# A change to a kernel

A Trainium2 kernel in raw Bass. Each change is traced through the code before it is run; then its result is given, and at the end why.

## The inputs

From the reference program:

~~~python
D_MODEL = 1024
BATCH = 1
SEQ = 512
DEPTH = 2
GRID_W = 64
CTX_LEN = 256
HEAD_DIM = 64
N_MIXERS = 4
GROUP_HEADS = D_MODEL // (N_MIXERS * HEAD_DIM)
GROUP_WIDTH = GROUP_HEADS * HEAD_DIM
KV_HEADS = GROUP_HEADS // 2
KV_WIDTH = KV_HEADS * HEAD_DIM
Q_BLOCK = 128
WINDOW = 128
ROPE_THETA = 10000.0
GLA_DK = HEAD_DIM // 2
GLA_KW = GROUP_HEADS * GLA_DK
GLA_GATE_RANK = 16
GLA_GATE_TAU = 16.0
GLA_CHUNK = 64
MLSTM_CHUNK = 64
D_FF = 4 * D_MODEL
N_MOD = 6
EPS = 1e-6
NEG = -1e30
IN_SPLITS = (GROUP_WIDTH, KV_WIDTH, KV_WIDTH,
             GROUP_WIDTH, KV_WIDTH, KV_WIDTH,
             GLA_KW, GLA_KW, GROUP_WIDTH, GROUP_WIDTH, 2 * GLA_GATE_RANK,
             GROUP_WIDTH, GROUP_WIDTH, GROUP_WIDTH, GROUP_WIDTH,
             2 * GROUP_HEADS, 2 * GROUP_HEADS)
IN_WIDTH = sum(IN_SPLITS)
kernel_name = 'hybrid_parallel_heads_dit_block'
_drawn_inputs = setup_inputs
def setup_inputs(seed: int = 0) -> dict:
    key = jax.random.key(seed)
    ks = jax.random.split(key, 24)
    f32 = jnp.float32
    nrm = lambda k, shape, s: jax.random.normal(k, shape, f32) * s
    D = D_MODEL
    return {
        'x': nrm(ks[0], (BATCH, SEQ, D), 1.0),
        'c': nrm(ks[1], (BATCH, D), 1.0),
        'ctx': nrm(ks[2], (BATCH, CTX_LEN, D), 1.0),
        'c_ctx': nrm(ks[3], (D,), 1.0),
        'w_mod': nrm(ks[4], (DEPTH, D, N_MOD * D), 0.5 * D ** -0.5),
        'b_mod': nrm(ks[5], (DEPTH, N_MOD * D), 0.02),
        'g_norm1': 1.0 + nrm(ks[6], (DEPTH, D), 0.02),
        'g_norm2': 1.0 + nrm(ks[7], (DEPTH, D), 0.02),
        'w_in': nrm(ks[8], (DEPTH, D, IN_WIDTH), D ** -0.5),
        'g_q_a': 1.0 + nrm(ks[9], (DEPTH, HEAD_DIM), 0.02),
        'g_k_a': 1.0 + nrm(ks[10], (DEPTH, HEAD_DIM), 0.02),
        'g_q_b': 1.0 + nrm(ks[11], (DEPTH, HEAD_DIM), 0.02),
        'g_k_b': 1.0 + nrm(ks[12], (DEPTH, HEAD_DIM), 0.02),
        'sink_b': nrm(ks[13], (DEPTH, GROUP_HEADS), 0.5),
        'w_gla_gate': nrm(ks[14], (DEPTH, 2, GLA_GATE_RANK, GLA_KW), GLA_GATE_RANK ** -0.5),
        'b_gla_gate': nrm(ks[15], (DEPTH, 2, GLA_KW), 0.1),
        'g_gla_out': 1.0 + nrm(ks[16], (DEPTH, HEAD_DIM), 0.02),
        'b_mlstm_i': nrm(ks[17], (DEPTH, 2, GROUP_HEADS), 0.1),
        'b_mlstm_f': 3.0 + nrm(ks[18], (DEPTH, 2, GROUP_HEADS), 0.5),
        'g_mlstm_out': 1.0 + nrm(ks[19], (DEPTH, HEAD_DIM), 0.02),
        'w_out': nrm(ks[20], (DEPTH, D, D), D ** -0.5),
        'w_mlp1': nrm(ks[21], (DEPTH, D, D_FF), D ** -0.5),
        'w_mlp2': nrm(ks[22], (DEPTH, D_FF, D), D_FF ** -0.5),
    }
def setup_inputs(seed=0):
    import zlib
    import numpy as np
    out = dict(_drawn_inputs(seed))
    spreads = {}
    factors = {'g_norm1': 6.718,
     'g_norm2': 4.381,
     'g_q_a': 8.0,
     'g_k_a': 8.0,
     'g_q_b': 8.0,
     'g_k_b': 8.0,
     'sink_b': 8.0,
     'b_gla_gate': 8.0,
     'g_gla_out': 8.0,
     'b_mlstm_i': 64.0,
     'g_mlstm_out': 64.0}
    for name, (base, spread) in spreads.items():
        noise = np.random.default_rng([zlib.crc32(name.encode()), seed]).standard_normal(out[name].shape)
        drawn = base * np.exp(spread * noise) if base else spread * noise
        out[name] = __import__('jax').numpy.asarray(drawn.astype(out[name].dtype))
    for name, factor in factors.items():
        out[name] = (out[name] * factor).astype(out[name].dtype)
    return out
~~~

## The kernel

This version passes the check below. Parts that the changes do not touch are left out, as marked.

~~~python
import numpy as np
import concourse.bass as bass
from concourse import mybir
F32 = mybir.dt.float32
F32R = mybir.dt.float32r
BF16 = mybir.dt.bfloat16
U8 = mybir.dt.uint8
ALU = mybir.AluOpType
ACT = mybir.ActivationFunctionType
AX_X = mybir.AxisListType.X
P = 128
D_MODEL = 1024
# ... lines 13 to 18 left out
KD = D_MODEL // P
TILES = T // P
LAT_TILES = SEQ // P
# ... lines 22 to 28 left out
WC = 256
MOD_SLOTS = N_MOD * D_MODEL // WC
IN_SLOTS = 12
OUT_SLOTS = D_MODEL // WC
QUARTERS = 4
BLOCKS = 4
PROJ = IN_SLOTS + OUT_SLOTS
LAYER_SLOTS = PROJ + QUARTERS * 2 * BLOCKS
PHASES = 14
FIRST_MODS = 8
# ... lines 39 to 41 left out
IN_MODS = len(MOD_AT)
OUT_MODS = (8, 0)
Q_MODS = 2
# ... lines 45 to 63 left out
C_IDENT, C_BLOCK, C_SWAP = 0, P, 2 * P
# ... lines 65 to 83 left out
class Tally:
    def __init__(self):
        self.n = 0
        self.term = None
    def add(self, k=1):
        self.n += k
        return self.at(0)
    def at(self, back):
        v = self.n + back
        return v if self.term is None else self.term + v
    def enter(self, i, per):
        self.start, self.per = self.n, per
        if i is not None:
            self.term = i * per
    def leave(self, times):
        assert self.n - self.start == self.per, (self.n, self.start, self.per)
        self.n = self.start + self.per * times
        self.term = None
def build(nc, x_in, ctx_in, w_big, w_mod, vecs, consts, gla_gate, rows, out):
    def place(name, off, shape, dt=F32):
        return nc.alloc_sbuf_tensor_at(name, [P] + list(shape), dt, offset=off)
    base = (nc.sbuf_base + 63) // 64 * 64
    cur = [base]
    def keep(name, shape, dt=F32):
        size = int(np.prod(shape)) * {F32: 4, F32R: 4, BF16: 2, U8: 1}[dt]
        off = cur[0]
# ... lines 110 to 152 left out
    block = cst[:, C_BLOCK:C_BLOCK + P]
# ... lines 154 to 159 left out
    TB = T * 4
    RH = cur[0]
    RS = RH + KD * TB
    RU = RS + KD * TB
    RV = RU + 16 * TB
# ... lines 165 to 173 left out
    first_mod = [place(f"first_mod{j}", a, [KD, WC]) for j, a in enumerate(first_at)]
# ... lines 175 to 197 left out
    HALF = T // 2
    OPB = 4 * HALF * 4
    op_at = (RU + KD * TB, RU + KD * TB + 2 * OPB, RV + OPB)
# ... lines 201 to 206 stand in the diff
    sqa = [hid[:, 2 * i:2 * i + 2, 0:HALF] for i in range(2)]
    raw_m = place("raw_m", RS, [KD, WC])
# ... lines 209 to 250 left out
    ps = nc.alloc_psum_tensor("ps", [P, 4096], F32)
    x_keep = nc.dram_tensor("x_keep", (P, KD * T), F32).ap()
# ... lines 253 to 258 stand in the diff
        return ps[:, 2048:4096].rearrange("p (h c) -> p h c", h=4)[:, :, 0:nt * P]
    def pair(g, a=0, n=1024):
        return bank(2 * (g % 2), a, n)
    S = {}
    def sem(name):
        if name not in S:
            S[name] = nc.alloc_semaphore(name)
        return S[name]
# ... lines 267 to 276 left out
    MLP_MODS = FIRST_MODS + IN_MODS + OUT_MODS[0]
    MODS_1 = MLP_MODS + QUARTERS * Q_MODS
# ... lines 279 to 282 left out
    def chunk(t, c_):
        return wide(t)[:, :, 256 * c_:256 * c_ + 256]
# ... lines 285 to 291 stand in the diff
        h = n_q(l) // 2
        return [(0, th * h, (th + 1) * h)]
# ... lines 294 to 325 left out
    def slot_done(w):
        l = min(w // PROJ, 1)
        s_ = w - PROJ * l
        return l * (2 * PROJ - 1 + 2 * PHASES * QUARTERS) + 2 * (s_ + 1) - (1 if s_ >= 1 else 0)
# ... lines 330 to 350 left out
        at = level_half(bb[d], l, li, d)[:, :, h - 1 if d == 0 else 0]
        return bc(at, h)
    blk = nc.Block()
    with blk:
        @blk.sync
        def _(sp):
# ... lines 357 to 359 left out
            for j in range(TILES):
                src = x_in[cols(j), :] if j < LAT_TILES else ctx_in[cols(j - LAT_TILES), :]
                sp.dma_start(xin[j][:], src).then_inc(sem(f"tile_landed{j}"), 16)
            mods = Tally()
            los, sums, wts = Tally(), Tally(), Tally()
            def load_mod(idx, to=raw[1]):
                if mods.term is not None or mods.n > 0:
                    sp.wait_ge(sem("mod_summed"), mods.at(0))
                sp.dma_start(to[:], idx).then_inc(sem("mod_landed"), 16)
                mods.add()
            def load_w(idx, w):
                if w == PROJ:
                    sp.wait_ge(sem("mw_lo"), 2 * PHASES * (QUARTERS - 1) + 24)
# ... lines 373 to 380 left out
            def load_row(i):
# ... lines 382 to 384 left out
                sp.dma_start(row_w, w_mod[MODS_1 + i // 2][:, at:at + D_MODEL]).then_inc(sem("row_landed"), 16)
            def load_block(name, i, part):
                b = ("11", "12", "21", "22").index(name)
                n = PROJ + part * BLOCKS + b
# ... lines 389 to 402 stand in the diff
            load_w(wslot(1), 1)
            sp.wait_ge(sem("cs_ready"), 1)
            sp.dma_start(cs_row.rearrange("o (k p) -> p (o k)", p=P), cs[:, :, 0],
                         allow_slow_non_contiguous=True).then_inc(sem("row_landed"), 16)
            load_mod(mslot(FIRST_MODS + 1))
            for l in range(DEPTH):
# ... lines 409 to 443 left out
                sp.wait_ge(sem("big_done"), slot_done(w0 + IN_SLOTS))
                load_block("21", 0, 0)
                load_block("22", 0, 0)
                load_mod(mslot(out_mod(l, 2)))
                load_mod(mslot(out_mod(l, 3)))
                sp.wait_ge(sem("lo_ready"), PROJ)
                load_block("11", 0, 0)
                for k in range(4, OUT_MODS[0]):
                    load_mod(mslot(out_mod(l, k)))
# ... lines 453 to 491 stand in the diff
                sp.dma_start(row_c, cs_row.to_broadcast([P, D_MODEL])).then_inc(sem("row_landed"), 16)
                load_row(0)
                load_w(wslot(LAYER_SLOTS + 1), PROJ + 1)
                sp.wait_ge(sem("x_done"), 8 + 14 * QUARTERS)
# ... lines 496 to 501 left out
        def _(gp):
            def low(n, r, raw_r=0):
                gp.wait_ge(sem("hi_ready"), n)
                nc.gpsimd.tensor_tensor(w_lo[r][:], raw[raw_r][:], w_hi[r][:].bitcast(F32),
                                        ALU.subtract).then_inc(sem("lo_ready"), 1)
# ... lines 507 to 570 left out
        def _(act):
            big = Tally()
# ... lines 573 to 582 left out
                    act.wait_ge(sem("big_done"), i * 16 + slot_done(w - 2))
# ... lines 584 to 586 left out
                        act.wait_ge(sem("big_done"), slot_done(PROJ - 1) + 2 * PHASES * QUARTERS - 2 * (PROJ + 1 - w))
                    elif w >= 2:
                        act.wait_ge(sem("big_done"), slot_done(w - 2))
# ... lines 590 to 595 left out
            own = Tally()
# ... lines 597 to 640 left out
                        ins.then_inc(sem("op_hi"), 1)
# ... lines 642 to 685 left out
            def gla_step(l, q):
# ... lines 687 to 701 left out
                def widest(hf):
# ... lines 703 to 705 left out
                    for a in range(2):
                        r = slice(64 * a, 64 * a + 64)
                        t0 = 64 - 64 * a
                        dst = sacc[r, :, j0 * P:(j0 + nt) * P].rearrange("p h (t c) -> p h t c", c=P)
                        src = heads_of(nt)[r].rearrange("p h (t c) -> p h t c", c=P)
# ... lines 711 to 803 left out
                            act.wait_ge(sem("big_done"), big.at(0))
# ... lines 805 to 814 left out
            def attention(l):
# ... lines 816 to 819 left out
                act.wait_ge(sem("big_done"), big.at(0))
                def probs(u, hb):
                    m, j, p = pairs[u]
                    lo, _, _ = key_span(m, j)
# ... lines 824 to 828 left out
                def evac(u):
                    m, j, _ = pairs[u]
# ... lines 831 to 902 left out
            def plain_quarter(n_t, w0, i, last):
# ... lines 904 to 907 left out
                for s in range(QW1 + QW2):
                    for m in range(2):
                        g = 2 * s + m
                        big.add()
                        if s < QW1:
                            act.wait_ge(sem("big_done"), big.at(0))
# ... lines 914 to 923 left out
            landed_n, sums, tsum, hev, xd = Tally(), Tally(), Tally(), Tally(), Tally()
            landed_n.n = 16
            def high_w(P_, c_):
                p, r, part = P_ % 7, P_ % 2, P_ // 7
                if p in (0, 1, 6):
                    name = {0: "11", 1: "12", 6: "22"}[p]
                    act.wait_ge(tile_landed(name), landed_n.at(16 * (part + 1)))
                    src = chunk(mlp_raw[name], c_)
                else:
                    act.wait_ge(sem("mw_sum"), sums.at(8 * part + {2: (3, 4), 3: (5, 7), 4: (1, 2), 5: (6, 8)}[p][c_]))
                    src = chunk(w_sum[r], c_) if p in (2, 3) else chunk(mlp_raw[{4: "11", 5: "12"}[p]], c_)
                act.wait_ge(sem("big_done"), big.at(2 * (P_ - 2) + c_ + 1))
                nc.scalar.activation(chunk(w_hi[r], c_), src, ACT.Copy).then_inc(sem("mw_hi"), 1)
            def mlp_quarter(l, n_t, first, last, norm_next=False):
# ... lines 938 to 950 stand in the diff
                            act.wait_ge(sem("hid_sq"), T_("hsq").at({0: 2, 1: 8, 5: 4}[p]))
# ... lines 952 to 959 stand in the diff
                    if P_ in (0, 2, 3):
                        act.wait_ge(sem("big_done"), big.at(2 * P_ + c_ + 1))
                        nc.scalar.activation(at, banks_of(P_, c_, h), ACT.Copy).then_inc(sem("kept"), 1)
                    elif P_ in (1, 4, 5, 6):
                        if P_ == 6:
                            act.wait_ge(sem("big_done"), big.at(2 * P_ + c_ + 1))
                        else:
                            act.wait_ge(sem("hid_ev"), hev.at(2 * PAST_SUMS.index(P_) + c_ + 1))
# ... lines 968 to 970 left out
                def square_x(P_, c_):
                    nh, th = LAST_OF_X[P_]
                    act.wait_ge(sem("x_done"), xd.at(2 * (P_ - 7) + c_ + 1))
# ... lines 974 to 980 stand in the diff
                                         ACT.Square).then_inc(sem("sq_ready"), 1)
                    sq[th] += 1
                for P_ in range(PHASES):
                    if P_ + 1 < PHASES or not last:
                        high_w(P_ + 1, 1)
                    past_sums(P_ - 1, 1)
                    done = 8 if P_ == 10 else P_ - 1
# ... lines 988 to 996 stand in the diff
                    past_sums(P_, 0)
                if norm_next:
                    split_hi(PROJ)
                    square_x(13, 0)
                    nc.scalar.activation(tbl[:, 0:1], eps[:], ACT.Ln)
                    rstd(slice(HALF, T), bank(5, 0, HALF))
# ... lines 1003 to 1006 left out
            for l in range(DEPTH):
# ... lines 1008 to 1021 left out
                for s in range(OUT_SLOTS):
# ... lines 1023 to 1025 left out
                    elif s == 2 and l == 0:
                        act.wait_ge(sem("big_done"), slot_done(w0 + IN_SLOTS + 2))
# ... lines 1028 to 1032 left out
                if l == DEPTH - 1:
                    norm(l, 2, n_t, x_total, split=MLP_1 + 1)
                    with act.Fori(0, QUARTERS - 1) as i:
                        big.enter(i, 16)
                        T_("sq2").enter(i, 8)
                        plain_quarter(n_t, MLP_1, i, False)
                    big.leave(QUARTERS - 1)
                    T_("sq2").leave(QUARTERS - 1)
                    plain_quarter(n_t, MLP_1 + 8 * (QUARTERS - 1), None, True)
# ... lines 1042 to 1048 stand in the diff
                        if t is not own:
# ... lines 1050 to 1055 stand in the diff
                    mlp_quarter(l, n_t, False, False)
                    counted()
                for t, per in looped:
                    t.leave(QUARTERS - 2)
                mlp_quarter(l, n_t, False, True, True)
                counted()
                x_total += 14 * QUARTERS
        @blk.vector
        def _(dve):
# ... lines 1065 to 1067 left out
            big = Tally()
            own = Tally()
            def step(ins):
                ins.then_inc(sem("dve_step"), 1)
                dve.wait_ge(sem("dve_step"), own.add())
# ... lines 1073 to 1192 left out
            def tokens(l, s, m):
                g = group_of(s, m)
                dve.wait_ge(sem("big_done"), big.at(0))
                j0, n = token_tiles(l, s, m)
                src = pair(g, 0, n * 256).rearrange("p (j c) -> p j c", j=n)
# ... lines 1198 to 1202 left out
                elif s == VD_SLOT:
                    dst = vd1[:, j0:j0 + n, :, 0:64]
                    src = pair(g, 0, n * 256).rearrange("p (j h c) -> p j h c", j=n, h=4)
# ... lines 1206 to 1208 left out
            def gla_step(l, q):
# ... lines 1210 to 1224 left out
                elif q == 13:
# ... lines 1226 to 1228 left out
                    for d in range(2):
                        v.tensor_copy(dex[:, d, :], ends[d])
                        last = v.tensor_tensor(ex[:, d, :].rearrange("p (j t) -> p j t", t=P), bc(ends[d], P),
# ... lines 1232 to 1343 left out
            def mlstm_gates(l, part):
# ... lines 1345 to 1368 left out
                elif part in (2, 3):
                    if part == 2:
                        step(v.tensor_tensor(r1[R, :], gates[R, :], gates[F, :], ALU.subtract))
                    for s in range(TILES // 2 * (part - 2), TILES // 2 * (part - 1)):
# ... lines 1373 to 1380 left out
                        if s < TILES - 1:
                            for d in range(2):
# ... lines 1383 to 1386 left out
                                last = v.tensor_tensor(mp[r, jn:jn + 1], gates[f, e:e + 1], gates[r, e:e + 1], ALU.add)
# ... lines 1388 to 1420 left out
            def attention(l):
# ... lines 1422 to 1425 left out
                def maxima(u, hb):
                    m, j, p = pairs[u]
                    lo, _, _ = key_span(m, j)
# ... lines 1429 to 1451 left out
                def sums(jj):
                    m, _, _ = pairs[2 * jj]
# ... lines 1454 to 1459 left out
                def tile_out(jj):
                    m, j, _ = pairs[2 * jj]
# ... lines 1462 to 1487 left out
            def mlstm(l):
# ... lines 1489 to 1494 left out
                for s in range(TILES):
# ... lines 1496 to 1512 left out
                    for d in range(2):
                        j = ORDER[d][s]
                        if s < TILES - 1:
                            dve.wait_ge(sem("ud_done"), T_("ud").add())
                            for p_ in range(2):
                                last = v.scalar_tensor_tensor(
# ... lines 1519 to 1562 left out
                dve.wait_ge(sem("big_done"), big.add())
# ... lines 1564 to 1591 left out
            sums, los, his, ophi, tsum, hsq, kept, xd, land = [Tally() for _ in range(9)]
            land.n = 16
            def norm_mlp(l, n_t):
# ... lines 1595 to 1603 left out
                for k in range(KD):
# ... lines 1605 to 1608 left out
                    if 2 <= k < 6:
                        dve.wait_ge(sem("op_hi"), ophi.n + k - 1)
                        v.tensor_tensor(op_lo[0][:, k - 2, 0:h], h_mlp[:, k - 2, 0:h],
                                        op_hi[0][:, k - 2, 0:h].bitcast(F32), ALU.subtract).then_inc(sem("op_lo"), 1)
                dve.wait_ge(sem("rstd_ready"), T_("rstd").add())
# ... lines 1614 to 1620 stand in the diff
                dve.wait_ge(tile_landed("21"), land.at(16 * (n + 1)))
# ... lines 1622 to 1634 stand in the diff
                    else:
# ... lines 1636 to 1649 stand in the diff
                p, r = P_ % 7, P_ % 2
                dve.wait_ge(sem("mw_hi"), his.at(2 * P_ + c_ + 1))
                src = chunk(w_sum[r], c_) if p in (2, 3) else chunk(
# ... lines 1653 to 1662 stand in the diff
                elif p == 3:
                    src = t2b[:, :, 0:h]
# ... lines 1665 to 1671 stand in the diff
                def evict(P_, c_):
                    if P_ < 7 and P_ not in PAST_SUMS:
                        return
                    dve.wait_ge(sem("big_done"), big.at(2 * P_ + c_ + 1))
                    if P_ < 7:
                        nh, th, n = {1: (0, 0, 0), 4: (1, 1, 2), 5: (0, 1, 4)}[P_]
                        dst = hid[:, 4 * nh + 2 * c_:4 * nh + 2 * c_ + 2, th * h:(th + 1) * h]
                        dve.wait_ge(sem("kept"), kept.at(n + c_ + 1))
                        v.tensor_tensor(dst, banks_of(P_, c_, h), dst, ALU.add).then_inc(sem("hid_ev"), 1)
                    else:
                        nh, th = {7: (0, 0), 8: (0, 0), 9: (1, 1), 10: (0, 1), 11: (1, 1), 12: (0, 1), 13: (1, 0)}[P_]
                        dve.wait_ge(sem("x_done"), xd.at(2 * (P_ - 7) + c_ - 1))
# ... lines 1684 to 1691 left out
                def s1(part, c_):
                    dve.wait_ge(tile_landed("22"), land.at(16 * (part + 1)))
                    dve.wait_ge(sem("big_done"), big.at(PHASES * part + c_ + 1))
                    v.tensor_tensor(chunk(w_sum[part], c_), chunk(raw21, c_), chunk(raw22, c_),
                                    ALU.add).then_inc(sem("mw_sum"), 1)
                def s2_s4(part, c_):
                    dve.wait_ge(sem("big_done"), big.at(PHASES * part + 2 + c_ + 1))
                    dve.wait_ge(sem("mw_sum"), sums.at(8 * part + 2))
                    s2 = chunk(w_sum[1 - part], c_)
                    v.tensor_tensor(s2, chunk(raw22, c_), chunk(raw[0], c_), ALU.subtract).then_inc(sem("mw_sum"), 1)
                    dve.wait_ge(sem("mw_sum"), sums.at(8 * part + (5, 7)[c_]))
                    dve.wait_ge(sem("mw_lo"), los.at(PHASES * part + 2 + c_ + 1))
                    at = chunk(raw[1], c_)
                    v.tensor_tensor(at, at, s2, ALU.subtract).then_inc(sem("mw_sum"), 1)
# ... lines 1706 to 1718 left out
                for P_ in range(PHASES):
                    part, p = P_ // 7, P_ % 7
                    after = P_ + 1 if P_ + 1 < PHASES or not last else None
# ... lines 1722 to 1724 left out
                        mod_result(0)
                    if p == 1:
# ... lines 1727 to 1745 stand in the diff
                        low_w(after, 1)
                    if P_ == 6 or P_ == 13 and not last:
# ... lines 1748 to 1751 left out
                    if norm_next and P_ == 13:
                        add_sq(4, 1, 1)
# ... lines 1754 to 1761 stand in the diff
                        s1(part, 0)
                    elif p == 1:
# ... lines 1764 to 1771 left out
            for l in range(DEPTH):
# ... lines 1773 to 1799 left out
                if l == DEPTH - 1:
                    norm(l, 2, n_t)
                    looped = [(big, 16), (T_("relu"), 8), (T_("hh2"), 8), (T_("xd"), 8)]
                    with dve.Fori(0, QUARTERS - 1) as i:
                        for t, per in looped:
                            t.enter(i, per)
                        plain_quarter(l, n_t)
                    for t, per in looped:
                        t.leave(QUARTERS - 1)
# ... lines 1809 to 1817 stand in the diff
                    for t, per in plain:
# ... lines 1819 to 1824 stand in the diff
                    mlp_quarter(l, n_t, i, False, False)
                    counted()
                for t, per in looped:
                    t.leave(QUARTERS - 2)
                mlp_quarter(l, n_t, QUARTERS - 1, False, True, norm_next=True)
                counted()
                T_("xd").n = xd.n
# ... lines 1832 to 1837 left out
        def _(pe):
# ... lines 1839 to 1857 left out
            mods, copies, wts = Tally(), Tally(), Tally()
            def mod_rows_of(at, w):
                for k in range(KD):
                    g = k % 4
                    ins = mm(ps[32 * g:32 * g + 32, at:at + WC], csw[:, k, :], w[:, k, :],
                             start=(k < 4), stop=(k >= KD - 4))
# ... lines 1864 to 1870 stand in the diff
                for m in range(2 * FIRST_MODS):
                    ins = mm(bank(6, 2 * m, 2), mod_rows[:, m * P:(m + 1) * P], row2, start=True, stop=True)
                ins.then_inc(sem("mod_cols"), 1)
            def mod_rows_sum(at=7 * 512 + 256, src=raw[1]):
                pe.wait_ge(sem("mod_landed"), mods.at(1) * 16)
                mod_rows_of(at, src).then_inc(sem("mod_summed"), 1)
            def mod_columns(to=bank(6, 0, 4)):
                mods.add()
# ... lines 1879 to 1896 left out
                            ins.then_inc(sem("big_done"), 1)
# ... lines 1898 to 1907 left out
                        ins.then_inc(sem("big_done"), 1)
# ... lines 1909 to 2066 left out
                            ins.then_inc(sem("big_done"), 1)
# ... lines 2068 to 2071 left out
            def attention(l):
# ... lines 2073 to 2078 left out
                def scores(u):
# ... lines 2080 to 2082 left out
                    ra, rb = slice(0, 64), slice(64, 128)
# ... lines 2084 to 2104 left out
                def transposes(u):
                    m, j, p = pairs[u]
                    lo, keys, _ = key_span(m, j)
# ... lines 2108 to 2123 left out
                def values(u):
                    m, j, p = pairs[u]
                    _, keys, _ = key_span(m, j)
# ... lines 2127 to 2249 left out
                                    ins.then_inc(sem("big_done"), 1)
# ... lines 2251 to 2263 left out
            def plain_quarter(n_t):
                for s in range(QW1 + QW2):
                    r = s % 2
                    pe.wait_ge(sem("lo_ready"), wts.add())
                    for m in range(2):
                        g = 2 * s + m
                        if g < 2:
                            if g == 0:
                                pe.wait_ge(sem("x_done"), T_("xd").at(0))
                        elif g < 10:
                            pe.wait_ge(sem("relu_done"), T_("relu").at(g - 9 if s >= QW1 else -1))
                        else:
                            pe.wait_ge(sem("x_done"), T_("xd").at(-1))
# ... lines 2277 to 2282 left out
                        else:
                            if g == 2 * QW1:
                                feature_group(g, r, m, (hid_hi, hid_lo), n_t, (sem("hid_ready"), T_("hid").at(0)))
                                T_("hid").add(8)
                            else:
# ... lines 2288 to 2296 stand in the diff
                def term(g, k):
                    for q, (w, hl) in enumerate(w3):
                        ins = mm(bank(base + g, 0, h), wide(w)[:, k, g * P:(g + 1) * P], ops[hl][:, k, 0:h],
                                 start=(p in FRESH and k == 0 and q == 0), stop=(k == 3 and q == 2),
                                 skip_group_check=True)
                    return ins
                for c_ in range(2):
                    pe.wait_ge(sem("mw_lo"), wlo.at(2 * P_ + c_ + 1))
                    if P_ in (1, 8) and c_ == 1:
                        pe.wait_ge(sem("mod_out"), mods_out.at(1))
                    if P_ in (0, 1):
                        pe.wait_ge(sem("x_done"), xd.at((-1, -3)[P_] + c_))
                    elif P_ in (2, 6, 8):
                        pe.wait_ge(sem("hid_ev"), hev.at({2: 0, 6: 2, 8: 4}[P_] + c_ + 1))
                    elif P_ == 4:
                        pe.wait_ge(sem("kept"), kept.at(4 + c_ + 1))
                    elif P_ == 7:
# ... lines 2314 to 2326 stand in the diff
                    ins.then_inc(sem("big_done"), 1)
# ... lines 2328 to 2336 stand in the diff
                    elif P_ == 7:
                        mod_columns()
                mod_columns()
            def half_sum(th):
                pe.wait_ge(sem("acc_added"), T_("acc").add(4 if th == 1 else 2))
                all_ones = ones[:, 0:1].to_broadcast([P, P])
                for a in range(2):
                    ins = mm(bank(4 + th, 0, HALF), all_ones, sqa[th][:, a, :], start=(a == 0), stop=(a == 1))
                ins.then_inc(sem("ms_ready"), 1)
            for l in range(DEPTH):
# ... lines 2347 to 2368 left out
                if l == DEPTH - 1:
                    T_("h").add(KD)
                    looped = [(wts, 8), (T_("relu"), 8), (T_("hid"), 8), (T_("xd"), 8)]
                    with pe.Fori(0, QUARTERS - 1) as i:
                        for t, per in looped:
                            t.enter(i, per)
                        plain_quarter(n_t)
                    for t, per in looped:
                        t.leave(QUARTERS - 1)
# ... lines 2378 to 2393 stand in the diff
                if j >= 2:
                    pe.wait_ge(sem("out_ready"), j - 1)
# ... lines 2396 to 2413 left out
    at, c = {}, 0
    for n, w in names:
        at[n] = np.arange(c, c + w)
# ... lines 2417 to 2465 left out
def kernel(**inputs):
# ... lines 2467 to 2470 left out
    slots, mods, vrows, gate, row_list = [], [], [a["c"][0].reshape(KD, P), a["c_ctx"].reshape(KD, P)], [], []
# ... lines 2472 to 2504 left out
~~~

## The check

Each version is built for the chip and then run in the instruction-level simulator with its race detector on. The run must end, and the outputs must be finite and agree with the reference within bounds. A version can fail by a data race, a semaphore race, a deadlock, NaN or inf, wrong values, a read of memory that it has not written, or a refusal by the build. The simulator fills memory that was never written with NaN and refuses most reads of bytes that still belong to an earlier tile.

## Change 1, to the kernel above

~~~diff
--- before.py
+++ after.py
@@ -201,6 +201,7 @@
     op_hi = [place(f"op_hi{r}", a, [4, HALF], F32R) for r, a in enumerate(op_at)]
     op_lo = [place(f"op_lo{r}", a + OPB, [4, HALF], F32R) for r, a in enumerate(op_at)]
     op_t = [place(f"op_t{r}", a + OPB, [4, HALF]) for r, a in enumerate(op_at)]
+    op_all = [place(f"op_all{r}", a, [2 * 4 * HALF]) for r, a in enumerate(op_at)]
     t2b = place("t2b", RV, [4, HALF])
     mod_part2 = place("mod_part2", RV + 3 * OPB, [WC])
     sqt = [hid[:, 2 * i:2 * i + 2, HALF:T] for i in range(2)]
@@ -253,6 +254,7 @@
     cs_row = nc.dram_tensor("cs_row", (1, D_MODEL), F32).ap()
     row_w = raw[1][:].rearrange("p k m -> p (k m)")[:, 0:D_MODEL]
     row_c = raw[1][:].rearrange("p k m -> p (k m)")[:, D_MODEL:2 * D_MODEL]
+    op_cache = nc.dram_tensor("op_cache", (7, P, 2 * 4 * HALF), F32).ap()
     def bank(b, a=0, n=512):
         return ps[:, b * 512 + a:b * 512 + a + n]
     def heads_of(nt):
@@ -285,7 +287,12 @@
     def part_of(t, kh, th, n_t):
         return t[:, 4 * kh:4 * kh + 4, th * (n_t // 2):(th + 1) * (n_t // 2)]
     def op_user_before(P_):
-        return {0: -2, 1: -1, 2: -3}.get(P_, P_ - 3)
+        return {0: -3, 1: -2, 2: -1, 7: 5, 8: 6, 9: 4}.get(P_, P_ - 3)
+    def buf(P_):
+        return P_ % 3 if P_ < 7 else (P_ + 1) % 3
+    def slot_landed(j):
+        return sem(f"slot_landed{j}")
+    IN_BUF = (3, 2, 2)
     def x_spans(l, th):
         if l == 0 and th == 1:
             return [(0, T // 2, SEQ), (1, SEQ, T)]
@@ -389,14 +396,15 @@
                 if isinstance(i, int):
                     src = wslot(n + 2 * BLOCKS * i)
                 else:
-                    src = w_big[bass.ds(i * (2 * BLOCKS) + n, 1)].rearrange("o p (k m) -> p (o k) m", k=KD)
+                    src = w_big[bass.ds(i[0] * (2 * BLOCKS) + n + 2 * BLOCKS * i[1], 1)].rearrange(
+                        "o p (k m) -> p (o k) m", k=KD)
                 sp.dma_start(mlp_raw[name][:], src).then_inc(tile_landed(name), 16)
             def wslot(n):
                 return w_big[n].rearrange("p (k m) -> p k m", k=KD)
             def mslot(n):
                 return w_mod[n].rearrange("p (k m) -> p k m", k=KD)
             for j in range(FIRST_MODS):
-                sp.dma_start(first_mod[j][:], mslot(j)).then_inc(sem(f"first_mod_landed{j}"), 16)
+                sp.dma_start(first_mod[j][:], mslot(j)).then_inc(slot_landed(j), 16)
             sp.dma_start(cload[:], consts[:, C_KEEP:C_ALL]).then_inc(sem("masks_landed"), 16)
             load_w(wslot(0), 0)
             load_mod(mslot(FIRST_MODS))
@@ -453,39 +461,70 @@
                 sp.wait_ge(sem("d_ready"), 1)
                 load_mod(mslot(MLP_MODS), raw_m)
                 load_block("12", 0, 0)
-                def mlp_loads(i, last):
+                bigs = Tally()
+                bigs.n = slot_done(PROJ - 1)
+                def mlp_loads(i, off, first, last):
                     def mod(j):
-                        if isinstance(i, int):
-                            load_mod(mslot(MLP_MODS + Q_MODS * i + j), raw_m)
+                        if i is None:
+                            load_mod(mslot(MLP_MODS + Q_MODS * off + j), raw_m)
                         else:
-                            load_mod(w_mod[bass.ds(i * Q_MODS + (MLP_MODS + j), 1)]
+                            load_mod(w_mod[bass.ds(i * Q_MODS + (MLP_MODS + Q_MODS * off + j), 1)]
                                      .rearrange("o p (k m) -> p (o k) m", k=KD), raw_m)
-                    for part in range(2):
-                        to = (i, 1) if part == 0 else (i + 1, 0)
-                        if part == 1:
-                            mod(1)
-                            if last:
-                                break
-                        sp.wait_ge(sem("mw_sum"), sums.at(8 * part + 4))
-                        load_block("21", *to)
-                        sp.wait_ge(sem("mw_lo"), los.at(PHASES * part + 10))
-                        load_block("11", *to)
-                        sp.wait_ge(sem("mw_lo"), los.at(PHASES * part + 12))
-                        load_block("12", *to)
-                        sp.wait_ge(sem("mw_lo"), los.at(PHASES * part + 14))
-                        load_block("22", *to)
-                        if part == 1:
-                            mod(2)
+                    def block(name, ahead, part):
+                        load_block(name, off + ahead if i is None else (i, off + ahead), part)
+                    def op_store(P_):
+                        sp.wait_ge(sem("op_lo"), 4 + P_)
+                        sp.dma_start(op_cache[P_], op_all[buf(P_)][:]).then_inc(slot_landed(buf(P_)), 16)
+                    def op_load(P_, ahead=0):
+                        sp.wait_ge(sem("big_done"), bigs.at(2 * op_user_before(P_) + 2 + 2 * PHASES * ahead))
+                        sp.dma_start(op_all[buf(P_)][:], op_cache[P_]).then_inc(slot_landed(buf(P_)), 16)
+                    def operand(P_):
+                        if first:
+                            op_store(P_)
+                        elif P_ >= 3:
+                            op_load(P_)
+                    operand(0)
+                    operand(1)
+                    operand(2)
+                    operand(3)
+                    sp.wait_ge(sem("mw_sum"), sums.at(4))
+                    block("21", 0, 1)
+                    operand(4)
+                    operand(5)
+                    sp.wait_ge(sem("mw_lo"), los.at(10))
+                    block("11", 0, 1)
+                    operand(6)
+                    sp.wait_ge(sem("mw_lo"), los.at(12))
+                    block("12", 0, 1)
+                    sp.wait_ge(sem("mw_lo"), los.at(14))
+                    block("22", 0, 1)
+                    for j in range(1, Q_MODS):
+                        mod(j)
+                    if not last:
+                        sp.wait_ge(sem("mw_sum"), sums.at(8 + 4))
+                        block("21", 1, 0)
+                        sp.wait_ge(sem("mw_lo"), los.at(PHASES + 10))
+                        block("11", 1, 0)
+                        sp.wait_ge(sem("mw_lo"), los.at(PHASES + 12))
+                        block("12", 1, 0)
+                        op_load(0, 1)
+                        sp.wait_ge(sem("mw_lo"), los.at(PHASES + 14))
+                        block("22", 1, 0)
+                        op_load(1, 1)
+                        mod(Q_MODS)
+                        op_load(2, 1)
                     sums.add(16)
                     los.add(2 * PHASES)
-                looped = [(sums, 16), (los, 2 * PHASES), (mods, Q_MODS)]
-                with sp.Fori(0, QUARTERS - 1) as i:
+                    bigs.add(2 * PHASES)
+                looped = [(sums, 16), (los, 2 * PHASES), (mods, Q_MODS), (bigs, 2 * PHASES)]
+                mlp_loads(None, 0, True, False)
+                with sp.Fori(0, QUARTERS - 2) as i:
                     for t, per in looped:
                         t.enter(i, per)
-                    mlp_loads(i, False)
+                    mlp_loads(i, 1, False, False)
                 for t, per in looped:
-                    t.leave(QUARTERS - 1)
-                mlp_loads(QUARTERS - 1, True)
+                    t.leave(QUARTERS - 2)
+                mlp_loads(None, QUARTERS - 1, False, True)
                 load_w(wslot(LAYER_SLOTS), PROJ)
                 sp.wait_ge(sem("mw_lo"), 2 * PHASES * (QUARTERS - 1) + 26)
                 sp.wait_ge(sem("row_landed"), 16)
@@ -938,13 +977,17 @@
                 h = n_t // 2
                 def high_a(P_):
                     p, part = P_ % 7, P_ // 7
-                    act.wait_ge(sem("big_done"), big.at(2 * op_user_before(P_ % PHASES) + 2 + 2 * PHASES * (P_ // PHASES)))
+                    u = op_user_before(P_)
+                    act.wait_ge(sem("big_done"), big.at(2 * u + 2))
+                    if first and 0 <= u < 7:
+                        act.wait_ge(slot_landed(buf(u)), 16 * (u // 3 + 2))
+                    t0 = 4 if first and part else 0
                     src_t = h_mlp if part != 1 else hid
                     if p in (2, 4, 6):
-                        act.wait_ge(sem("t_sum"), tsum.at(4 * part + {2: 1, 4: 3, 6: 4}[p]))
-                        src = op_t[P_ % PHASES % 3][:, :, 0:h]
+                        act.wait_ge(sem("t_sum"), tsum.at(t0 + {2: 1, 4: 3, 6: 4}[p]))
+                        src = op_t[buf(P_)][:, :, 0:h]
                     elif p == 3:
-                        act.wait_ge(sem("t_sum"), tsum.at(4 * part + 2))
+                        act.wait_ge(sem("t_sum"), tsum.at(t0 + 2))
                         src = t2b[:, :, 0:h]
                     else:
                         if part == 1:
@@ -952,8 +995,7 @@
                         elif P_ == 1:
                             act.wait_ge(sem("h_mlp"), T_("hm").n)
                         src = part_of(src_t, int(p > 0), int(p == 5), n_t)
-                    nc.scalar.activation(op_hi[P_ % PHASES % 3][:, :, 0:h], src,
-                                         ACT.Copy).then_inc(sem("op_hi"), 4 if p == 0 and part != 1 else 1)
+                    nc.scalar.activation(op_hi[buf(P_)][:, :, 0:h], src, ACT.Copy).then_inc(sem("op_hi"), 1)
                 def past_sums(P_, c_):
                     nh, th = {0: (0, 0), 1: (0, 0), 2: (1, 1), 3: (0, 1), 4: (1, 1), 5: (0, 1), 6: (1, 0)}.get(P_, (0, 0))
                     at = hid[:, 4 * nh + 2 * c_:4 * nh + 2 * c_ + 2, th * h:(th + 1) * h]
@@ -974,7 +1016,7 @@
                     added = sum(max(0, q - 1) for q in sq)
                     to = sqt[c_] if sq[th] else sqa[th]
                     if sq[th]:
-                        act.wait_ge(sem("t_sum"), tsum.at(7))
+                        act.wait_ge(sem("t_sum"), tsum.at(3))
                     if sq[th] and added:
                         act.wait_ge(sem("acc_added"), T_("acc").n + max(1, added - 1))
                     nc.scalar.activation(to, xT[:, 4 * nh + 2 * c_:4 * nh + 2 * c_ + 2, th * h:(th + 1) * h],
@@ -988,9 +1030,9 @@
                     if norm_next and P_ != 9 and done in LAST_OF_X:
                         square_x(done, 0)
                         square_x(done, 1)
-                    if P_ == 0 and not first or 7 <= P_ < 13 or P_ == 13 and not last:
+                    if 6 <= P_ < 13:
                         high_a(P_ + 1)
-                    if P_ < 6:
+                    if P_ < 5 and first:
                         high_a(P_ + 2)
                     if P_ + 2 < PHASES or not last:
                         high_w(P_ + 2, 0)
@@ -1042,7 +1084,7 @@
                     continue
                 norm_mlp(l, n_t)
                 xd.n = x_total
-                looped = [(big, 2 * PHASES), (landed_n, 32), (sums, 16), (tsum, 8), (hev, 6), (own, 8), (xd, 14),
+                looped = [(big, 2 * PHASES), (landed_n, 32), (sums, 16), (tsum, 4), (hev, 6), (own, 8), (xd, 14),
                           (T_("hsq"), 8)]
                 def counted():
                     for t, per in looped:
@@ -1050,6 +1092,7 @@
                             t.add(per)
                 mlp_quarter(l, n_t, True, False)
                 counted()
+                tsum.add(4)
                 with act.Fori(0, QUARTERS - 2) as i:
                     for t, per in looped:
                         t.enter(i, per)
@@ -1614,7 +1657,7 @@
                 for k in range(KD):
                     scaled(1, k)
                     if k == 3:
-                        low_a(l, n_t, 1)
+                        low_a(l, n_t, 1, True)
                 mod_out(out_mod(0, 7))
                 T_("hm").add(2 * KD)
             def s3(n, c_):
@@ -1622,13 +1665,17 @@
                 dve.wait_ge(sem("mw_lo"), los.at(PHASES * n + c_ + 1))
                 at = chunk(raw[0], c_)
                 v.tensor_tensor(at, at, chunk(raw21, c_), ALU.subtract).then_inc(sem("mw_sum"), 1)
-            def t_sum(l, n_t, part, n, ahead=0):
+            def t_sum(l, n_t, part, n, first):
                 h = n_t // 2
                 src = hid if part else h_mlp
+                t0 = 4 if first and part else 0
                 if n != 2:
                     P_ = 7 * part + {1: 2, 3: 4, 4: 6}[n]
-                    to = op_t[P_ % 3][:, :, 0:h]
-                    dve.wait_ge(sem("big_done"), big.at(2 * op_user_before(P_) + 2 + 2 * PHASES * ahead))
+                    to = op_t[buf(P_)][:, :, 0:h]
+                    u = op_user_before(P_)
+                    dve.wait_ge(sem("big_done"), big.at(2 * u + 2))
+                    if first and 0 <= u < 7:
+                        dve.wait_ge(slot_landed(buf(u)), 16 * (u // 3 + 2))
                 if n == 1:
                     if part:
                         dve.wait_ge(sem("hid_sq"), hsq.at(6))
@@ -1636,14 +1683,14 @@
                         dve.wait_ge(sem("h_mlp"), T_("hm").n)
                     a, b = part_of(src, 0, 1, n_t), part_of(src, 0, 0, n_t)
                 elif n == 2:
-                    dve.wait_ge(sem("t_sum"), tsum.at(4 * part + 1))
-                    to, a, b = t2b[:, :, 0:h], part_of(src, 1, 1, n_t), op_t[(7 * part + 2) % 3][:, :, 0:h]
+                    dve.wait_ge(sem("t_sum"), tsum.at(t0 + 1))
+                    to, a, b = t2b[:, :, 0:h], part_of(src, 1, 1, n_t), op_t[buf(7 * part + 2)][:, :, 0:h]
                 elif n == 3:
                     a, b = part_of(src, 1, 1, n_t), part_of(src, 0, 1, n_t)
                 else:
                     if part:
                         dve.wait_ge(sem("hid_sq"), hsq.at(8))
-                    dve.wait_ge(sem("t_sum"), tsum.at(4 * part + 3))
+                    dve.wait_ge(sem("t_sum"), tsum.at(t0 + 3))
                     a, b = part_of(src, 1, 0, n_t), t2b[:, :, 0:h]
                 v.tensor_tensor(to, a, b, ALU.subtract).then_inc(sem("t_sum"), 1)
             def low_w(P_, c_):
@@ -1653,10 +1700,10 @@
                     mlp_raw[{0: "11", 1: "12", 4: "11", 5: "12", 6: "22"}[p]], c_)
                 v.tensor_tensor(chunk(w_lo[r], c_), src, chunk(w_hi[r], c_).bitcast(F32),
                                 ALU.subtract).then_inc(sem("mw_lo"), 1)
-            def low_a(l, n_t, P_):
+            def low_a(l, n_t, P_, first):
                 h = n_t // 2
-                p, r = P_ % 7, P_ % PHASES % 3
-                dve.wait_ge(sem("op_hi"), ophi.at(4 + P_ if P_ < PHASES else 21))
+                p, r = P_ % 7, buf(P_)
+                dve.wait_ge(sem("op_hi"), ophi.at(4 + P_ if first else P_ - 6))
                 lo = op_lo[r][:, :, 0:h]
                 if p in (2, 4, 6):
                     src = op_t[r][:, :, 0:h]
@@ -1665,7 +1712,7 @@
                 else:
                     src = part_of(hid if P_ // 7 == 1 else h_mlp, int(p > 0), int(p == 5), n_t)
                 v.tensor_tensor(lo, src, op_hi[r][:, :, 0:h].bitcast(F32),
-                                ALU.subtract).then_inc(sem("op_lo"), 4 if P_ == PHASES else 1)
+                                ALU.subtract).then_inc(sem("op_lo"), 1)
             def mlp_quarter(l, n_t, i, first, last, norm_next=False):
                 h = n_t // 2
                 mt = modt[l][:].rearrange("p (m c) -> p m c", c=2)
@@ -1727,19 +1774,20 @@
                         s1(part, 1)
                     elif p == 2:
                         s2_s4(part, 1)
-                        t_sum(l, n_t, part, 3)
-                    elif p == 4:
-                        t_sum(l, n_t, part, 4)
+                        if first or part:
+                            t_sum(l, n_t, part, 3, first)
+                    elif p == 4 and (first or part):
+                        t_sum(l, n_t, part, 4, first)
                     if P_ == 7:
-                        t_sum(l, n_t, 1, 1)
+                        t_sum(l, n_t, 1, 1, first)
                     if after is not None:
                         low_w(after, 0)
-                    if P_ == 0 and not first or P_ >= 7 and after is not None:
-                        low_a(l, n_t, P_ + 1)
-                    if p == 0:
-                        t_sum(l, n_t, part, 2)
-                    if P_ < 6:
-                        low_a(l, n_t, P_ + 2)
+                    if 6 <= P_ < 13:
+                        low_a(l, n_t, P_ + 1, first)
+                    if p == 0 and (first or part):
+                        t_sum(l, n_t, part, 2, first)
+                    if P_ < 5 and first:
+                        low_a(l, n_t, P_ + 2, first)
                     if P_ == 7:
                         mod_copy(rows)
                     if after is not None:
@@ -1754,8 +1802,6 @@
                         add_sq(5, 1, 0)
                         add_sq(6, 1, 1)
                     evict(P_, 0)
-                    if P_ == 12 and not last:
-                        t_sum(l, n_t, 0, 1, 1)
                     if P_ == 13:
                         mod_copy(rows)
                     if p == 0:
@@ -1809,9 +1855,9 @@
                     plain_quarter(l, n_t)
                     continue
                 norm_mlp(l, n_t)
-                t_sum(l, n_t, 0, 1)
+                t_sum(l, n_t, 0, 1, True)
                 xd.n = T_("xd").n
-                plain = [(big, 2 * PHASES), (sums, 16), (los, 2 * PHASES), (his, 2 * PHASES), (ophi, 17), (tsum, 8), (hsq, 8),
+                plain = [(big, 2 * PHASES), (sums, 16), (los, 2 * PHASES), (his, 2 * PHASES), (ophi, 7), (tsum, 4), (hsq, 8),
                          (kept, 6), (xd, 14), (land, 32)]
                 looped = plain + [(mod_n, Q_MODS), (sum_n, Q_MODS)]
                 def counted():
@@ -1819,6 +1865,7 @@
                         t.add(per)
                 mlp_quarter(l, n_t, 0, True, False)
                 counted()
+                ophi.add(10), tsum.add(4)
                 with dve.Fori(0, QUARTERS - 2) as i:
                     for t, per in looped:
                         t.enter(i, per)
@@ -1864,7 +1911,7 @@
                 return ins
             def first_mods(a, b):
                 for j in range(a, b):
-                    pe.wait_ge(sem(f"first_mod_landed{j}"), 16)
+                    pe.wait_ge(slot_landed(j), 16)
                     mod_rows_of(j * WC, first_mod[j]).then_inc(sem("mod_used"), 1)
             def first_mods_columns():
                 pe.wait_ge(sem("mod_rows_ready"), 2)
@@ -2288,9 +2335,10 @@
                                 feature_group(g, r, m, (hid_hi, hid_lo), n_t)
                             T_("xd").add()
             wlo, oplo, hev, hsq, kept, xd = [Tally() for _ in range(6)]
-            def product(P_, n_t):
+            opl = [Tally() for _ in range(3)]
+            def product(P_, n_t, first):
                 h = n_t // 2
-                p, r, ra = P_ % 7, P_ % 2, P_ % 3
+                p, r, ra = P_ % 7, P_ % 2, buf(P_)
                 base = 4 if p in Y_PHASES else 0
                 ops = (op_hi[ra], op_lo[ra])
                 w3 = ((w_hi[r], 0), (w_hi[r], 1), (w_lo[r], 0))
@@ -2314,13 +2362,16 @@
                         pe.wait_ge(sem("hid_sq"), hsq.at(6 + c_ + 1))
                     elif P_ in (9, 11, 13):
                         pe.wait_ge(sem("x_done"), xd.at({9: 2, 11: 6, 13: 8}[P_] + c_ + 1))
-                    if P_ == 0:
+                    if P_ == 0 and first:
                         for k in range(4):
                             pe.wait_ge(sem("op_lo"), oplo.at(k + 1))
                             for g in (2 * c_, 2 * c_ + 1):
                                 ins = term(g, k)
                     else:
-                        pe.wait_ge(sem("op_lo"), oplo.at(4 + P_))
+                        if first or P_ >= 7:
+                            pe.wait_ge(sem("op_lo"), oplo.at(4 + P_ if first else P_ - 6))
+                        else:
+                            pe.wait_ge(slot_landed(ra), opl[ra].at(16 * (P_ // 3 + 1)))
                         for g in (2 * c_, 2 * c_ + 1):
                             for k in range(4):
                                 ins = term(g, k)
@@ -2328,9 +2379,9 @@
                     if (P_, c_) == (13, 0):
                         pe.wait_ge(sem("x_done"), xd.at(12))
                         mod_rows_sum(7 * 512, raw_m)
-            def mlp_quarter(l, n_t):
+            def mlp_quarter(l, n_t, first):
                 for P_ in range(PHASES):
-                    product(P_, n_t)
+                    product(P_, n_t, first)
                     if P_ == 6:
                         pe.wait_ge(sem("hid_ev"), hev.at(6))
                         mod_rows_sum(7 * 512, raw_m)
@@ -2378,16 +2429,24 @@
                     plain_quarter(n_t)
                     continue
                 xd.n = T_("xd").n
-                plain = [(wlo, 2 * PHASES), (oplo, 17), (hev, 6), (hsq, 8), (kept, 6), (xd, 14)]
+                plain = [(wlo, 2 * PHASES), (oplo, 7), (hev, 6), (hsq, 8), (kept, 6), (xd, 14)]
+                plain += [(opl[r], 16 * IN_BUF[r]) for r in range(3)]
                 looped = plain + [(mods, Q_MODS), (mods_out, Q_MODS), (copies, Q_MODS)]
-                with pe.Fori(0, QUARTERS) as i:
+                def counted():
+                    for t, per in plain:
+                        t.add(per)
+                mlp_quarter(l, n_t, True)
+                counted()
+                oplo.add(10)
+                for t in opl:
+                    t.add(16)
+                with pe.Fori(0, QUARTERS - 1) as i:
                     for t, per in looped:
                         t.enter(i, per)
-                    mlp_quarter(l, n_t)
-                    for t, per in plain:
-                        t.add(per)
+                    mlp_quarter(l, n_t, False)
+                    counted()
                 for t, per in looped:
-                    t.leave(QUARTERS)
+                    t.leave(QUARTERS - 1)
                 T_("xd").n = xd.n
             pe.wait_ge(sem("x_done"), T_("xd").n)
             for j in range(LAT_TILES):
~~~

### Trace

1. Hunks in order.
- `op_all[r]`: F32 alias of 3072 floats at `op_at[r]`, covering `op_hi[r]` and `op_lo[r]`/`op_t[r]`.
- `op_cache`: DRAM, (7, P, 3072).
- `op_user_before` remapped; new `buf`, `slot_landed`, `IN_BUF`.
- `load_block` takes a tuple index; first mods increment `slot_landed{j}`.
- SP `mlp_loads`: first quarter peeled, `op_store`, `op_load`, tally `bigs`.
- ACT `high_a`: `buf`, `t0`, store waits, fewer calls; `square_x` waits `tsum.at(3)`; tsum per 4.
- DVE `t_sum`, `low_a`: the same; ophi per 7, tsum per 4.
- PE `product`: waits on `op_lo` or `slot_landed`; first quarter peeled; `opl` tallies.

2. Sizes. `mlp_quarter` has spans at `T // 2, SEQ` and `SEQ, T`, and tiles come from x and ctx, so T = 768, HALF = 384, OPB = 6144 bytes. `op_all` is 12288 bytes = 2·OPB, inside existing regions, so no SBUF is added. The quarter code runs for l = 0 only (`l == DEPTH - 1` continues). `half_sum` and `sqt` use HALF, which indicates h = 384; the `n_t` line is left out. With h = 384 `op_hi[:, :, 0:h]` and `op_lo[:, :, 0:h]` cover all stored bytes. Both DMA sides are F32, so the SP queue needs no cast.

3. Buffer map. buf(0..6) = 0,1,2,0,1,2,0; buf(7..13) = 2,0,1,2,0,1,2. Previous users: 7←5 (buffer 2), 8←6 (0), 9←4 (1), 10←7, 13←10. For the next quarter, 0←11 (−3, buffer 0), 1←12 (−2, buffer 1), 2←13 (−1, buffer 2). All agree with `op_user_before`.

4. `op_hi` counts. The ophi total of the first quarter is 7 + 10 = 17. Phase 0 takes 4 increments in `norm_mlp` (`ophi.n + k - 1`, k = 2..5). Phase 1 gives 5. `high_a(2..6)` at P_ = 0..4 give 6..10, and `high_a(7..13)` at P_ = 6..12 give 11..17. `low_a` waits for 4 + P_, which matches. Later quarters have only 7..13, waited as `P_ - 6` = 1..7 on base 17, 24, 31. `op_lo` follows the same pattern with oplo 7 + 10. `op_store` waits for absolute `4 + P_`, correct for a count starting at 0.

5. `t_sum` counts. First quarter: 1 (before the quarter), 2 (P_=0), 3 (P_=2), 4 (P_=4), 5..8 in part 1 with t0 = 4; total 8 = 4 + 4. Later quarters have four, t0 = 0. `square_x` in the last quarter: base 8+4+4 = 16, `at(3)` = 19, the third of part 1, as `at(7)` was before.

6. `slot_landed` values. First mods give 16 each. Stores: buffer 0 phases 0, 3, 6 → 32, 48, 64; buffer 1 phases 1, 4 → 32, 48; buffer 2 phases 2, 5 → 32, 48. The ACT/DVE wait `16 * (u // 3 + 2)` gives 32 for u = 0..2, 48 for u = 3..5, 64 for u = 6. PE `opl[0]` after the first quarter is 48 + 16 = 64, so loads are waited at 80, 96, 112; `opl[1]` = 48 gives 64, 80. Per quarter three, two and two loads, equal to `IN_BUF`.

7. Can two DMAs share one of these semaphores in flight? The Trainium skill, "DMA: Bandwidth & Descriptors", warns that a wait can then be filled by the later DMA. Store 3 waits `op_lo` 7; `low_a(3)` waits `op_hi` 7; `high_a(3)` waited `slot_landed0` ≥ 32. Stores 4, 5, 6 chain alike (`t_sum` n=3 waits slot 1 ≥ 32, n=4 slot 0 ≥ 48). Store 0 follows PE's wait of 16 in `first_mods` through `big_done slot_done(w0 + IN_SLOTS)` on SP. `op_load(0, 1)` waits product 11, which needed `high_a(8)` (slot 0 ≥ 64). `op_load(3)` waits `bigs.at(2)`, product 0, which waited for load 0. One DMA per semaphore at a time.

8. DRAM read after write. Load 0 follows product 11, hence `high_a(8)`, with stores 0, 3, 6 landed. Loads 1 and 2 follow products 12 and 13, after `t_sum` for phase 9 (slot 1 ≥ 48) and `high_a(7)` (slot 2 ≥ 48). All seven stores have landed before their loads.

9. Writes over a buffer being stored. `high_a(3)`, `(5)`, `(7)`, `(8)` carry the wait directly, and `low_a` follows by `op_hi`. `t_sum` into `op_t` for phases 4, 6, 9 carries it; phase 11 has u = 8, never stored. `high_a(4)`, `(6)`, `(9)` wait both. In later quarters `high_a(7)` waits product 5, which waited for load 5. Loads over buffers: `op_load(1, 1)` waits `2*(-2)+2+28` = 26, product 12 complete; the ACT and DVE accesses to buffer 1 precede it through `op_lo`. `t_sum` n=2 of part 1 reads `op_t[buf(9)]` at P_=7, before `low_a(9)` at P_=8; `low_a(9)` waits `op_hi` of phase 9, which follows `high_a(8)`; `high_a(9)` waits `t_sum` t0+1 only. Is the read ordered before the overwrite? Both are on DVE, whose queue the Trainium skill, "PSUM — Partial Sum Buffer", gives as strict FIFO, and the read is the earlier instruction with `low_w`, `evict` and `s1` between; the hazard is write-after-read on one in-order engine.

10. Removed waits. PE phases 0..6 in later quarters lose the `op_lo` chain. The PSUM guards (`x_done`, `hid_ev`, `kept`) and `mw_lo` remain. `t2b` write in part 1 of a later quarter: its former readers are `high_a(10)`, `low_a(10)` and `t_sum` n=4 of the previous quarter; `t_sum` n=1 before it waits product 4 of this quarter, far later. ACT's `kept` copies into `hid` at P_=0 wait product 0, after product 13, which needed `low_a(13)` and all earlier `hid` reads (`t_sum` n=4 feeds `high_a(13)`; `low_a(12)` feeds product 12).

11. Deadlock, first quarter. SP order: stores 0..3 (`op_lo` 4..7), `mw_sum` 4, block 21, stores 4, 5, `mw_lo` 10, block 11, store 6, `mw_lo` 12. `low_a(3)` at P_=1 needs `high_a(3)`, needing store 0 and product 0. `low_a(4)` at P_=2 needs store 1, `low_a(5)` at P_=3 store 2, `low_a(6)` at P_=4 store 3; all issued earlier. `mw_lo` 10 is `low_w(4,1)` at P_=3. Blocks of part 1 are needed from P_=5 on. `high_a(7)` needs store 5 and `high_a(8)` store 6, issued by then.

12. Deadlock, later quarters. `op_load(3)` needs product 0; `mw_sum` 4 arises by P_=1; load 4 needs product 1, load 5 product 2, load 6 product 3, after `mw_lo` 10 (DVE P_=3, which needs no later load). At the end, `op_load(0, 1)` needs product 11, before `mw_lo` 28 (`low_w(13,1)`, P_=12). `op_load(1, 1)` needs product 12, after blocks 21, 11, 12, 22 are issued. `mod(Q_MODS)` waits `mod_summed` of the previous mod, which PE sums at (13, 0), and SP issues it before `op_load(2, 1)`, which waits product 13. No cycle.

13. Indices. Loop i = 0, 1 with off = 1: block slot `i*8 + n + 8*(1 + ahead)` gives quarters 1, 2 and next 2, 3. Mod index `MLP_MODS + 2(i+1) + j` matches. Tallies: SP adds 2 mods per trip; PE `mods` add 2 per quarter, peeled or looped. `load_mod` uses `mods.at(0)` consistently. `bigs.n = slot_done(PROJ - 1)` = 31, the base the ACT wait in the weight split uses. `h_mlp` operands do not depend on the quarter, so cached values are exact.

14. Weighing. No count, order or index fault was found. The riskiest new access is `op_load` writing `op_all[buf(P_)]` over operands that PE reads as `op_hi`/`op_lo`; it is closed by `sp.wait_ge(sem("big_done"), bigs.at(2 * op_user_before(P_) + 2 + ...))` and by PE's `slot_landed(ra)` wait. Remaining risk lies in the left-out lines and the F32 alias over F32R operands. The version is expected to pass.

Verdict before the run: it passes the check (chance of passing: 72 in 100).

### Result

The version read memory that it had not written, or went out of bounds.

~~~text
RuntimeError: Attempt to read data for sbuf tensor op_all0_155 (id: 112) accessed memory that's potentially conflicting with
  - op_hi0_146 (line 104, 
~~~

## Why change 1 failed

Another version passed the same check. Against the failing version:

~~~diff
--- before.py
+++ after.py
@@ -201,7 +201,6 @@
     op_hi = [place(f"op_hi{r}", a, [4, HALF], F32R) for r, a in enumerate(op_at)]
     op_lo = [place(f"op_lo{r}", a + OPB, [4, HALF], F32R) for r, a in enumerate(op_at)]
     op_t = [place(f"op_t{r}", a + OPB, [4, HALF]) for r, a in enumerate(op_at)]
-    op_all = [place(f"op_all{r}", a, [2 * 4 * HALF]) for r, a in enumerate(op_at)]
     t2b = place("t2b", RV, [4, HALF])
     mod_part2 = place("mod_part2", RV + 3 * OPB, [WC])
     sqt = [hid[:, 2 * i:2 * i + 2, HALF:T] for i in range(2)]
@@ -254,7 +253,7 @@
     cs_row = nc.dram_tensor("cs_row", (1, D_MODEL), F32).ap()
     row_w = raw[1][:].rearrange("p k m -> p (k m)")[:, 0:D_MODEL]
     row_c = raw[1][:].rearrange("p k m -> p (k m)")[:, D_MODEL:2 * D_MODEL]
-    op_cache = nc.dram_tensor("op_cache", (7, P, 2 * 4 * HALF), F32).ap()
+    op_cache = nc.dram_tensor("op_cache", (7, 2, P, 4 * HALF), F32).ap()
     def bank(b, a=0, n=512):
         return ps[:, b * 512 + a:b * 512 + a + n]
     def heads_of(nt):
@@ -474,10 +473,14 @@
                         load_block(name, off + ahead if i is None else (i, off + ahead), part)
                     def op_store(P_):
                         sp.wait_ge(sem("op_lo"), 4 + P_)
-                        sp.dma_start(op_cache[P_], op_all[buf(P_)][:]).then_inc(slot_landed(buf(P_)), 16)
+                        for x, t in enumerate((op_hi, op_lo)):
+                            sp.dma_start(op_cache[P_, x].rearrange("p (k t) -> p k t", k=4),
+                                         t[buf(P_)][:].bitcast(F32)).then_inc(slot_landed(buf(P_)), 16)
                     def op_load(P_, ahead=0):
                         sp.wait_ge(sem("big_done"), bigs.at(2 * op_user_before(P_) + 2 + 2 * PHASES * ahead))
-                        sp.dma_start(op_all[buf(P_)][:], op_cache[P_]).then_inc(slot_landed(buf(P_)), 16)
+                        for x, t in enumerate((op_hi, op_lo)):
+                            sp.dma_start(t[buf(P_)][:].bitcast(F32),
+                                         op_cache[P_, x].rearrange("p (k t) -> p k t", k=4)).then_inc(slot_landed(buf(P_)), 16)
                     def operand(P_):
                         if first:
                             op_store(P_)
@@ -980,7 +983,7 @@
                     u = op_user_before(P_)
                     act.wait_ge(sem("big_done"), big.at(2 * u + 2))
                     if first and 0 <= u < 7:
-                        act.wait_ge(slot_landed(buf(u)), 16 * (u // 3 + 2))
+                        act.wait_ge(slot_landed(buf(u)), 16 + 32 * (u // 3 + 1))
                     t0 = 4 if first and part else 0
                     src_t = h_mlp if part != 1 else hid
                     if p in (2, 4, 6):
@@ -1675,7 +1678,7 @@
                     u = op_user_before(P_)
                     dve.wait_ge(sem("big_done"), big.at(2 * u + 2))
                     if first and 0 <= u < 7:
-                        dve.wait_ge(slot_landed(buf(u)), 16 * (u // 3 + 2))
+                        dve.wait_ge(slot_landed(buf(u)), 16 + 32 * (u // 3 + 1))
                 if n == 1:
                     if part:
                         dve.wait_ge(sem("hid_sq"), hsq.at(6))
@@ -2371,7 +2374,7 @@
                         if first or P_ >= 7:
                             pe.wait_ge(sem("op_lo"), oplo.at(4 + P_ if first else P_ - 6))
                         else:
-                            pe.wait_ge(slot_landed(ra), opl[ra].at(16 * (P_ // 3 + 1)))
+                            pe.wait_ge(slot_landed(ra), opl[ra].at(32 * (P_ // 3 + 1)))
                         for g in (2 * c_, 2 * c_ + 1):
                             for k in range(4):
                                 ins = term(g, k)
@@ -2430,7 +2433,7 @@
                     continue
                 xd.n = T_("xd").n
                 plain = [(wlo, 2 * PHASES), (oplo, 7), (hev, 6), (hsq, 8), (kept, 6), (xd, 14)]
-                plain += [(opl[r], 16 * IN_BUF[r]) for r in range(3)]
+                plain += [(opl[r], 32 * IN_BUF[r]) for r in range(3)]
                 looped = plain + [(mods, Q_MODS), (mods_out, Q_MODS), (copies, Q_MODS)]
                 def counted():
                     for t, per in plain:
~~~

The message reports a read under the name `op_all0` of bytes that belong to `op_hi0`. `op_all[0]` is placed at `op_at[0]` with 3072 floats (12288 bytes), over `op_hi[0]` and `op_lo[0]` (6144 bytes each). Its first access is `sp.dma_start(op_cache[P_], op_all[buf(P_)][:])` in `op_store(0)`. That is a read after `op_lo` reaches 4, when ACT has filled the bytes as `op_hi[0]` and DVE as `op_lo[0]`. Nothing has yet written under `op_all0`; only `op_load` would, and it comes later. The deciding rule is the checker's, seen in the message: most reads of bytes that still belong to another tensor are refused, a DMA's source read such as this one among them, however well they are ordered. The older alias `op_t` is safe because `t_sum` writes it under its own name before `high_a` and `low_a` read it.

The repair deletes `op_all`, reshapes `op_cache` to `(7, 2, P, 4 * HALF)`, and stores and loads `op_hi` and `op_lo` through `.bitcast(F32)` under their own names. Two DMAs per phase give 32 per phase, so the waits become `16 + 32 * (u // 3 + 1)`, `32 * (P_ // 3 + 1)` and `32 * IN_BUF[r]`. This removes the alias and moves the same bytes. By the code only the checker objects: the addresses are identical and `sp.wait_ge(sem("op_lo"), 4 + P_)` orders the read (chip not run).

The trace in hindsight. Step 2 went wrong: "With h = 384 `op_hi[:, :, 0:h]` and `op_lo[:, :, 0:h]` cover all stored bytes." It showed that the bytes are written and assumed that this makes them readable under any name. No step asked who writes `op_all` before `op_store(0)` reads it. The diff prints only two uses of `op_all`, the store as source and the later load as destination, so the answer was nobody. Step 14 named "the F32 alias over F32R operands" as a remaining risk without following it, and ranked `op_load` as riskiest although `op_store` comes first; PE reading `op_hi` after a load under `op_all` would likely be refused too (not run).

Step 9 closed the `op_t` write-after-read on FIFO order, which is issue order only. What closes it is a chain: `low_a(9)` waits for `high_a(9)`, which ACT issues after `high_w(9, 0)`, and `high_w(9, 0)` waits on `mw_sum` for `s1(1, 0)`, which DVE issues after that `t_sum` read. The conclusion of step 9 stands, and the repair passed with these lines unchanged. The counts in steps 3 to 6 hold.

To carry over. When a change places a new SBUF tensor over existing ones, find its first access: if that is a read and the bytes were last written under another name, the simulator refuses most such reads, a DMA's source read among them, even with correct semaphores. Use the writer's tensor, with a bitcast if needed.
